# A change to a kernel

A Trainium2 kernel in Tile. Each change is traced through the code before it is run; then its result is given, and at the end why.

## The inputs

From the reference program:

~~~python
D_MODEL = 2048
BATCH = 1
SEQ = 256
DEPTH = 1
N_HEADS = 16
N_KV_HEADS = 4
HEAD_DIM = 128
ROPE_DIM = HEAD_DIM // 4
ROPE_THETA = 500000.0
IDX_HEADS = 16
IDX_DIM = 64
IDX_ROPE_DIM = IDX_DIM // 4
TOPK_MAX = 256
Q_BLOCK = 128
D_INNER = 2 * D_MODEL
SSM_HEAD_DIM = 64
SSM_HEADS = D_INNER // SSM_HEAD_DIM
SSM_GROUPS = 8
SSM_STATE = 128
CONV_WIDTH = 4
CHUNK = 128
CONV_CH = D_INNER + 2 * SSM_GROUPS * SSM_STATE
D_FF = 5504
LN_EPS = 1e-5
RMS_EPS = 1e-5
DEEPNORM_ALPHA = (2 * DEPTH) ** 0.25
DEEPNORM_BETA = (8 * DEPTH) ** -0.25
IN_WIDTHS = (N_HEADS * HEAD_DIM, N_KV_HEADS * HEAD_DIM, N_KV_HEADS * HEAD_DIM,
             IDX_HEADS * IDX_DIM, IDX_DIM, IDX_HEADS,
             D_INNER, CONV_CH, SSM_HEADS, 2 * D_MODEL)
W_IN_TOTAL = sum(IN_WIDTHS)
kernel_name = "hybrid_dsa_mamba2_macaron_deepnorm"
_first_inputs = setup_inputs
~~~

The reference program's inputs, by name, type and shape:

~~~text
x: float32 [1, 256, 2048]
ln1_g: float32 [1, 2048]
ln1_b: float32 [1, 2048]
ffn1_w_gu: float32 [1, 2048, 11008]
ffn1_w_down: float32 [1, 5504, 2048]
w_in: float32 [1, 2048, 18576]
conv_w: float32 [1, 4, 6144]
conv_b: float32 [1, 6144]
dt_bias: float32 [1, 64]
A_log: float32 [1, 64]
D_skip: float32 [1, 64]
ssm_norm_w: float32 [1, 4096]
w_o_attn: float32 [1, 2048, 2048]
w_o_ssm: float32 [1, 4096, 2048]
w_out: float32 [1, 2048, 2048]
ln2_g: float32 [1, 2048]
ln2_b: float32 [1, 2048]
ffn2_w_gu: float32 [1, 2048, 11008]
ffn2_w_down: float32 [1, 5504, 2048]
ln3_g: float32 [1, 2048]
ln3_b: float32 [1, 2048]
~~~

## The kernel

This version passes the check below. Parts that the changes do not touch are left out, as marked.

~~~python
import math
from contextlib import ExitStack
import numpy as np
import concourse.bass as bass
import concourse.tile as tile
from concourse import mybir
from concourse._compat import with_exitstack
F32 = mybir.dt.float32
FR = mybir.dt.float32r
I32 = mybir.dt.int32
AF = mybir.ActivationFunctionType
ALU = mybir.AluOpType
AX = mybir.AxisListType
P = 128
S = 256
NT = 2
D = 2048
DC = D // P
# ... lines 19 to 22 left out
NH = 64
N_HEADS = 16
N_KV = 4
IDX_HEADS = 16
N_TOP = 64
ALPHA = 2.0 ** 0.25
LN_EPS = 1e-5
RMS_EPS = 1e-5
NEG_CAUSAL = -2.0e38
NEG_TAKEN = -3.0e38
# ... lines 33 to 39 stand in the diff
B0 = XS0 + DI
C0 = B0 + 1024
DT0 = C0 + 1024
GA0 = DT0 + NH
GS0 = GA0 + D
def _r(a, n):
    return np.arange(a, a + n)
def _gu_cols():
    out = []
    for b in range(0, DFF, 256):
        n = min(256, DFF - b)
        out.append(np.concatenate([_r(b, n), _r(DFF + b, n)]))
# ... lines 52 to 54 left out
def _in_cols():
# ... lines 56 to 59 left out
    blocks["ga"] = [_r(GA0 + c, 512) for c in range(0, D, 512)]
    blocks["gs"] = [_r(GS0 + c, 512) for c in range(0, D, 512)]
    ssd = []
    for g in range(G):
        ssd.append(np.concatenate([_r(B0 + 128 * g, 128), _r(C0 + 128 * g, 128)]))
        ssd.append(_r(XS0 + 512 * g, 512))
        ssd.append(_r(Z0 + 512 * g, 512))
    blocks["ssd"] = ssd
    return blocks
IN_ORDER = ("att", "ga", "ssd", "gs")
def _chunks(nk, n, lead=False):
# ... lines 71 to 77 left out
def _offsets(cols, nk):
    offs, at = [], 0
# ... lines 80 to 84 left out
    def __init__(self, w, off, nk, n, act, done, name, start=None, lead=False):
        self.w, self.off, self.nk, self.n, self.act, self.done, self.name = w, off, nk, n, act, done, name
        self.start, self.lead = start, lead
@with_exitstack
def hybrid_layer(ctx: ExitStack, tc: tile.TileContext, A, out, dbg=None):
# ... lines 90 to 92 left out
    slots = ctx.enter_context(tc.tile_pool(name="slots", bufs=8))
    rawp = ctx.enter_context(tc.tile_pool(name="rawp", bufs=3))
    splitp = ctx.enter_context(tc.tile_pool(name="splitp", bufs=4))
    tmp = ctx.enter_context(tc.tile_pool(name="tmp", bufs=1))
    psg = ctx.enter_context(tc.tile_pool(name="psg", bufs=4, space=bass.MemoryType.PSUM))
    psa = ctx.enter_context(tc.tile_pool(name="psa", bufs=4, space=bass.MemoryType.PSUM))
    dram = ctx.enter_context(tc.tile_pool(name="dram", bufs=1, space=bass.MemoryType.DRAM))
    ctx.enter_context(tc.manual_schedule())
    uid = [0]
    def nm(s):
        uid[0] += 1
        return f"{s}_{uid[0]}"
    def slot(shape, dt=F32, name="slot"):
        return slots.tile(shape, dt, name=nm(name), tag="slot")
    def unit(i, shape=(P, 512), dt=F32):
        return tmp.tile(list(shape), dt, name=nm(f"u{i}"), tag=f"u{i}")
    def aux(shape=(P, 512)):
        return psa.tile(list(shape), F32, name=nm("aux"), tag="aux")
# ... lines 111 to 115 left out
    rows = consts.tile([P, 192], F32, name="rows")
    ident = cst[:, 0:128]
    tri = cst[:, 128:256]
    negT = cst[:, 256:384]
    lnp = par[:, 0:64].rearrange("p (k c) -> p k c", k=4)
    norm_w = par[:, 64:96]
# ... lines 122 to 129 stand in the diff
                try:
                    next(ch[0])
# ... lines 132 to 143 stand in the diff
            ck = pc["chunk"]
            raw = rawp.tile([P, CHUNK], F32, name=nm("raw"), tag="raw")
            nc.sync.dma_start(raw[:, :ck * n], bass.AP(tensor=job.w.tensor,
                                                       offset=job.w.offset + job.off + k0 * n * P,
# ... lines 148 to 164 stand in the diff
        for c0, cn in _chunks(job.nk, job.n, job.lead):
            for k0 in range(c0, c0 + cn, pk):
                pieces.append(dict(job=job, k0=k0, nk=min(pk, c0 + cn - k0), chunk=cn if k0 == c0 else 0))
        job.count = len(pieces) - job.first
    def begin(j):
        j.ps = [psg.tile([P, 512], F32, name=nm("ps"), tag="ps") for _ in range(NT)]
        if j.start:
            fast.append(j.start())
    def mm(i, tset):
        pc = pieces[i]
        j = pc["job"]
        for kk in range(pc["nk"]):
            kc = pc["k0"] + kk
            hi, lo = j.act(kc)
            st, sp = kc == 0, kc == j.nk - 1
            for t in tset:
                o = j.ps[t][:, :j.n]
                xh, xl = hi[:, t * P:(t + 1) * P], lo[:, t * P:(t + 1) * P]
                nc.tensor.matmul(o, xh, pc["hi"][:, kk, :], start=st, stop=False, skip_group_check=True)
                nc.tensor.matmul(o, xh, pc["lo"][:, kk, :], start=False, stop=False, skip_group_check=True)
# ... lines 185 to 191 stand in the diff
        for j in jobs_:
            if not skip:
                begin(j)
            run_pieces(j, skip, j.count)
            skip = 0
            j.done(j.ps)
    def rsqrt1(y, v):
        w = tmp.tile([P, 2], F32, name=nm("nw1"), tag="nw1", bufs=2)
        a = w[:, 0:1]
        nc.vector.tensor_scalar(y.bitcast(I32), v.bitcast(I32), 1, None, op0=ALU.logical_shift_right)
        nc.vector.tensor_scalar(y.bitcast(I32), y.bitcast(I32), -1.0, float(0x5F3759DF), op0=ALU.mult, op1=ALU.add)
        for _ in range(3):
            nc.vector.scalar_tensor_tensor(a, y, v, y, op0=ALU.mult, op1=ALU.mult)
            nc.vector.tensor_scalar(a, a, -0.5, 1.5, op0=ALU.mult, op1=ALU.add)
            nc.vector.tensor_mul(y, y, a)
    def ln_stats(stats, t):
        w = tmp.tile([P, 8], F32, name=nm("ve"), tag="ve", bufs=2)
        mv, var, rstd, nmr = w[:, 0:2], w[:, 2:3], w[:, 3:4], w[:, 4:5]
        nc.vector.bn_aggr(mv, stats[:, t])
        nc.vector.tensor_scalar(var, mv[:, 1:2], LN_EPS, None, op0=ALU.add)
        rsqrt1(rstd, var)
        nc.vector.scalar_tensor_tensor(nmr, mv[:, 0:1], -1.0, rstd, op0=ALU.mult, op1=ALU.mult)
# ... lines 214 to 220 stand in the diff
        def norm(t):
            jl.evac(t)
            rstd, nmr = ln_stats(stats, t)
            for c in range(4):
                cs = slice(c * 512, (c + 1) * 512)
                nc.scalar.activation(y[:, t, cs], y[:, t, cs], AF.Identity, bias=nmr, scale=rstd)
        def turn(c, t):
            pt = aux((P, 4, P))
            for k in range(4):
                nc.tensor.transpose(pt[:, k], y[:, t, (4 * c + k) * P:(4 * c + k + 1) * P], ident)
            f = unit(t, (P, 4, P))
            hi, lo = (v[:, 4 * c:4 * c + 4, t * P:(t + 1) * P] for v in (tiles["hi"], tiles["lo"]))
            for k in range(4):
                kc = 4 * c + k
                nc.vector.tensor_scalar(f[:, k], pt[:, k], lnp[:, 2 * which, kc:kc + 1],
                                        lnp[:, 2 * which + 1, kc:kc + 1], op0=ALU.mult, op1=ALU.add)
            nc.scalar.copy(hi, f)
            (nc.gpsimd if c else nc.vector).tensor_sub(lo, f, hi.bitcast(F32))
# ... lines 239 to 243 left out
        act["hi"] = tiles["hi"] = slot([P, DC, S], FR, "act_hi")
        act["lo"] = tiles["lo"] = slot([P, DC, S], FR, "act_lo")
# ... lines 246 to 248 left out
        f = jn.first
# ... lines 250 to 262 left out
        fast.append(rest())
        def store():
            for _ in range(5):
                yield
            gb = slot([P, 2, D], F32, "gb")
            r = A["lnrows"]
            nc.gpsimd.dma_start(gb, bass.AP(tensor=r.tensor, offset=r.offset + 2 * which * D,
                                            ap=[[0, P], [D, 2], [1, D]]))
            yield
            yield
            for t in range(NT):
                for cb in range(4):
                    cs = slice(cb * 512, (cb + 1) * 512)
                    nc.gpsimd.tensor_mul(y[:, t, cs], y[:, t, cs], gb[:, 0, cs])
# ... lines 277 to 283 stand in the diff
        r = {}
        def start():
            if cb == 0:
                fin["y"] = slot([P, NT, D], F32, "y")
                fin["stats"] = tmp.tile([P, NT, 4, 6], F32, name=nm("stats"), tag="stats")
            for t in range(NT):
                r[t] = unit(4 + t)
                nc.scalar.dma_start(r[t], res[t * P:(t + 1) * P, cs])
            yield
        def evac(t):
            yt = fin["y"][:, t, cs]
            nc.vector.scalar_tensor_tensor(yt, r[t], ALPHA, j.ps[t], op0=ALU.mult, op1=ALU.add)
            nc.vector.bn_stats(fin["stats"][:, t, cb, :], yt)
        def done(ps):
            def work():
                for t in range(NT):
                    evac(t)
                    yield
            fast.append(work())
        j.start, j.evac, j.done = start, evac, done
        return j
    def ffn(wgu, wdn, get_act, res):
        ht = {}
        fin = {}
        def h_tiles(q):
            if q not in ht:
                nk = min(16, FC - 16 * q)
                ht[q] = (slot([P, nk, S], FR, "h_hi"), slot([P, nk, S], FR, "h_lo"))
            return ht[q]
        def gu_done(b, w):
# ... lines 314 to 327 stand in the diff
                        for t in range(NT):
                            nc.tensor.transpose(pt[:, ff, t * P:(t + 1) * P], hs[t][:, ff * P:(ff + 1) * P], ident)
                    kc = 2 * b
# ... lines 331 to 336 stand in the diff
        def h_act(kc):
            hi, lo = ht[kc // 16]
            return hi[:, kc % 16], lo[:, kc % 16]
        jobs_ = []
        for b, (off, nk, n) in enumerate(_offsets(_gu_cols(), DC)):
            jobs_.append(Gemm(wgu, off, nk, n, get_act, gu_done(b, n // 2), "gu"))
        for b, (off, nk, n) in enumerate(_offsets(_plain_cols(D), FC)):
            jobs_.append(with_norm(Gemm(wdn, off, nk, n, h_act, None, "dn"), b, res, fin))
        return jobs_, fin
    act = {}
    def get_act(kc):
# ... lines 348 to 354 stand in the diff
        [("qi", 12, 4, 0), ("k", 0, 2, 256)],
        [("k", 2, 2, 0), ("v", 0, 2, 256)],
        [("v", 2, 2, 0), ("q", 0, 2, 256)],
        [("q", 2, 4, 0)],
        [("q", 6, 4, 0)],
        [("q", 10, 4, 0)],
        [("q", 14, 2, 0)],
    ]
    def rope(ev, t, off, nh, hd):
# ... lines 364 to 366 left out
        u = unit(2, (P, 2, 256))
        xv = ev[:, off:off + nh * hd].rearrange("p (h d) -> p h d", d=hd)
        a = u[:, 0, :nh * rot].rearrange("p (h d) -> p h d", d=rot)
        b = u[:, 1, :nh * rot].rearrange("p (h d) -> p h d", d=rot)
        bc = lambda v, n: v[:, None, :].to_broadcast([P, nh, n])
# ... lines 372 to 375 left out
    WIDTH = {"ki": 64, "wi": 16, "dt": 64, "qi": 64, "q": 128, "k": 128, "v": 128}
    def att_done(b):
        segs = ATT_SEGS[b]
        def first():
            mx["qT"] = slot([P, N_HEADS, S], F32, "qT")
            kv = slot([P, 4096], F32, "kv")
            at = slot([P, 320], F32, "tables")
# ... lines 383 to 390 left out
        def work(ps):
            evs = []
            spans = [(off, off + nh * WIDTH[k]) for k, _, nh, off in segs if k != "v"]
            c0, c1 = min(x[0] for x in spans), max(x[1] for x in spans)
            for t in range(NT):
                ev = unit(t)
# ... lines 397 to 402 left out
                        nc.vector.tensor_copy(sm["wi"][:, t], ps[t][:, off:off + 16])
# ... lines 404 to 413 left out
            for k, h0, nh, off in segs:
                if k == "ki":
# ... lines 416 to 420 left out
                    pt = aux((P, S))
# ... lines 422 to 425 left out
                elif k in ("q", "k", "qi"):
                    dst = mx[k + "T"]
                    h, ncol = (h0 // 2, nh // 2) if k == "qi" else (h0, nh)
                    for c in range(0, ncol, 2):
                        pt = aux((P, 2, S))
# ... lines 431 to 440 left out
        def f(ps):
            if b == 0:
                first()
            fast.append(work(ps))
        return f
    def dt_work():
        w = unit(6, (P, 4, 2 * NH))
        x_ = sm["dt"].rearrange("p t h -> p (t h)")
        e, s, s2, acc = (w[:, i] for i in range(4))
        ea = sm["ea"]
        nc.vector.scalar_tensor_tensor(e, x_, -1.0, x_, op0=ALU.mult, op1=ALU.min)
        nc.scalar.activation(e, e, AF.Exp)
        nc.scalar.activation(ea, rows[:, 64:128], AF.Exp)
        yield
        nc.vector.tensor_scalar(s2, e, 2.0, None, op0=ALU.add)
# ... lines 456 to 458 left out
        nc.vector.tensor_scalar(acc, s2, 2.0 / 19, 2.0 / 17, op0=ALU.mult, op1=ALU.add)
        yield
        for k in (15, 13, 11, 9, 7, 5, 3, 1):
            nc.vector.tensor_mul(acc, acc, s2)
            nc.vector.tensor_scalar(acc, acc, 2.0 / k, None, op0=ALU.add)
# ... lines 464 to 466 left out
        nc.vector.scalar_tensor_tensor(x_, x_, 0.0, acc, op0=ALU.max, op1=ALU.add)
        dta = w[:, 0].rearrange("p (t h) -> p t h", t=NT)
        for t in range(NT):
            nc.vector.scalar_tensor_tensor(dta[:, t], sm["dt"][:, t], -1.0, ea, op0=ALU.mult, op1=ALU.mult)
        yield
        pa = aux((P, 3, NH))
        for t in range(NT):
# ... lines 474 to 479 stand in the diff
        nc.vector.tensor_scalar(ea, ea, 0.25, None, op0=ALU.mult)
        nc.vector.tensor_scalar(x_, x_, 0.5, None, op0=ALU.mult)
        nc.vector.tensor_scalar(sm["dh"], rows[:, 128:192], 0.5, None, op0=ALU.mult)
        yield
        pt = aux((P, NT, P))
        for t in range(NT):
            nc.tensor.transpose(pt[:NH, t], sm["a"][:, t], ident)
        at = unit(6, (P, NT, P))
        nc.scalar.copy(at[:NH], pt[:NH])
        yield
        nc.scalar.dma_start(adr.rearrange("t h l -> h t l"), at[:NH])
    def indexer():
        sc = mx["sc"] = unit(4, (P, NT, S))
        am = mx["am"] = unit(5, (P, NT, S))
        low = mx["low"]
        for t in range(NT):
            nk = (t + 1) * P
            nh = 512 // nk
            for h0 in range(0, IDX_HEADS, 2 * nh):
                lgs = [aux((P, nh, nk)) for _ in range(2)]
                for j in range(nh):
                    for o in range(2):
# ... lines 502 to 519 stand in the diff
            nc.vector.tensor_scalar(fill, low, -1.0, -NEG_CAUSAL, op0=ALU.add, op1=ALU.mult)
            nc.vector.tensor_mul(sc[:, t, dg], sc[:, t, dg], low)
            nc.vector.tensor_add(sc[:, t, dg], sc[:, t, dg], fill)
            yield
            for i in range(N_TOP // 8):
                m8 = tmp.tile([P, 8], F32, name=nm("m8"), tag="m8", bufs=2)
# ... lines 526 to 530 left out
            nc.vector.tensor_mul(am[:, t, dg], am[:, t, dg], low)
            nc.vector.tensor_scalar(am[:, t, :nk], am[:, t, :nk], -1.0, -MASKED, op0=ALU.add, op1=ALU.mult)
            yield
    def attention():
        mx["at_hi"] = slot([P, N_HEADS, S], FR, "at_hi")
        mx["at_lo"] = slot([P, N_HEADS, S], FR, "at_lo")
        todo = [(kv, t) for kv in range(N_KV) for t in range(NT)]
        live, n = [], 0
        while todo or live:
            if todo and n % 5 == 0:
                live.append(attend(*todo.pop(0)))
            n += 1
            for u in list(live):
                try:
                    next(u)
                except StopIteration:
                    live.remove(u)
            yield
    def attend(kv, t):
        scale = P ** -0.5
        nk = (t + 1) * P
        nh = 512 // nk
        ts_ = slice(t * P, nk)
        st = tmp.tile([P, 3, 4], F32, name=nm("st"), tag="st", bufs=2)
# ... lines 555 to 561 left out
        for j0, sp in sps:
# ... lines 563 to 565 left out
            pr += [p_[:, j] for j in range(nh)]
            if j0 + nh < 4:
                yield
        nc.vector.tensor_scalar(st[:, 0], st[:, 0], -scale, None, op0=ALU.mult)
        yield
        for j in range(4):
            nc.scalar.activation(pr[j], pr[j], AF.Exp, bias=st[:, 0, j:j + 1], scale=scale,
                                 accum_out=st[:, 1, j:j + 1])
        yield
        nc.vector.reciprocal(st[:, 2], st[:, 1])
        for j in range(4):
            nc.vector.tensor_scalar(pr[j], pr[j], st[:, 2, j:j + 1], None, op0=ALU.mult)
        yield
        pv, pend = None, []
        for c in range(t + 1):
            pt = aux((P, 4, P))
            for j in range(4):
                nc.tensor.transpose(pt[:, j], pr[j][:, c * P:(c + 1) * P], ident)
            pT = unit(4 - c, (P, 4, P))
            nc.scalar.copy(pT, pt)
            pend.append(pT)
            if c:
                pv = aux((P, 4, P))
                nc.tensor.matmul(pv, mx["V"][:, 0, kv * P:(kv + 1) * P], pend[0], start=True, stop=False)
            yield
        if pv is None:
            pv = aux((P, 4, P))
        nc.tensor.matmul(pv, mx["V"][:, t, kv * P:(kv + 1) * P], pend[t], start=t == 0, stop=True)
# ... lines 594 to 599 stand in the diff
            if cb == 0:
                mx[key] = slot([P, NT, D], F32, key)
            for t in range(NT):
                nc.scalar.activation(mx[key][:, t, cb * 512:(cb + 1) * 512], ps[t], AF.Tanh, scale=0.5)
                yield
        return lambda ps: fast.append(work(ps))
    def oa_done(cb):
        def work(ps):
            for t in range(NT):
                m = mx["ga"][:, t, cb * 512:(cb + 1) * 512]
                nc.vector.scalar_tensor_tensor(m, m, 1.0, ps[t], op0=ALU.add, op1=ALU.mult)
                yield
        return lambda ps: fast.append(work(ps))
    def os_done(cb):
        cs = slice(cb * 512, (cb + 1) * 512)
        def work(ps):
            if cb == 0:
# ... lines 617 to 697 stand in the diff
        hs = slice(8 * g, 8 * g + 8)
# ... lines 699 to 814 stand in the diff
        def f(kc):
            if name == "s":
                return mx["s_hi", kc // 16][:, kc % 16], mx["s_lo", kc // 16][:, kc % 16]
            return mx[name + "_hi"][:, kc], mx[name + "_lo"][:, kc]
        return f
    ic = _in_cols()
    gin = {k: [(A["in_" + k], o) for o in _offsets(ic[k], DC)] for k in IN_ORDER}
    def in_jobs(key, done, sel=slice(None)):
        return [Gemm(w, o[0], o[1], o[2], get_act, done(i), key) for i, (w, o) in list(enumerate(gin[key]))[sel]]
    def ssd_done(i):
        return (bc_done, x_done, z_done)[i % 3](i // 3)
    x = A["x"]
    scr1 = dram.tile([S, D], F32, name="scr1")
    scr2 = dram.tile([S, D], F32, name="scr2")
    adr = dram.tile([NT, NH, P], F32, name="adr")
    f1, fin1 = ffn(A["gu1"], A["dn1"], get_act, x)
    j_att = in_jobs("att", att_done)
    j_ga = in_jobs("ga", lambda cb: gate_done("ga", cb))
    j_gs = in_jobs("gs", lambda cb: gate_done("gs", cb))
    j_s0 = in_jobs("ssd", ssd_done, slice(0, 12))
    j_s1 = in_jobs("ssd", ssd_done, slice(12, 24))
    j_oa = plain(A["oa"], from_mx("at"), DC, oa_done)
    j_os = plain(A["os"], from_mx("s"), DI // P, os_done)
    fin2 = {}
    j_ow = plain(A["ow"], from_mx("m"), DC, lambda cb: None)
    for cb, j in enumerate(j_ow):
        with_norm(j, cb, scr1, fin2)
    f2, fin3 = ffn(A["gu2"], A["dn2"], get_act, scr2)
    f1[0].lead = True
    for js in (f1, j_att, j_ga, j_s0, j_oa, j_s1, j_gs, j_os, j_ow, f2):
# ... lines 845 to 847 left out
    xr = slot([P, DC, S], F32, "xr")
    act["hi"] = slot([P, DC, S], FR, "x_hi")
    act["lo"] = slot([P, DC, S], FR, "x_lo")
    for q in range(8):
        ks = slice(2 * q, 2 * q + 2)
        nc.sync.dma_start(xr[:, ks], A["xT"][:, ks])
# ... lines 854 to 860 stand in the diff
    def run_to_norm(js):
        run(js[:-1])
        begin(js[-1])
        run_pieces(js[-1], 0, js[-1].count - 2)
    run_to_norm(f1)
    boundary(f1[-1], j_att[0], fin1, 0, scr1)
    run(j_att[1:])
    run(j_ga)
    run(j_s0)
    run(j_oa)
# ... lines 871 to 876 stand in the diff
    run(f2[1:-1])
    jl = f2[-1]
    begin(jl)
    gb = slot([P, 2, D], F32, "gb")
# ... lines 881 to 887 stand in the diff
        jl.evac(t)
        rstd, nmr = ln_stats(fin3["stats"], t)
        for cb in range(4):
            cs = slice(cb * 512, (cb + 1) * 512)
            yt = y[:, t, cs]
            nc.scalar.activation(yt, yt, AF.Identity, bias=nmr, scale=rstd)
            nc.vector.tensor_mul(yt, yt, gb[:, 0, cs])
            (nc.gpsimd if cb % 2 else nc.vector).tensor_add(yt, yt, gb[:, 1, cs])
            nc.sync.dma_start(out[t * P:(t + 1) * P, cs], yt)
    for t in range(NT):
        for i in range(len(pieces) - 4, len(pieces)):
            mm(i, [t])
        finish(t)
def pack(w, cols, lead=False):
    nk = w.shape[0] // P
    out = []
    for b, c in enumerate(cols):
# ... lines 905 to 907 left out
def _consts():
# ... lines 909 to 914 left out
    for at, rot in ((512, 32), (640, 16)):
        inv = (1.0 / (500000.0 ** (np.arange(0, rot, 2, dtype=np.float32) / np.float32(rot)))).astype(np.float32)
        ang = np.arange(S, dtype=np.float32)[:, None] * inv[None, :]
        cs, sn = np.cos(ang).astype(np.float32), np.sin(ang).astype(np.float32)
# ... lines 919 to 944 left out
def kernel(**inputs):
# ... lines 946 to 948 left out
    arrays, args = {}, {}
    for name, a in layout(inputs).items():
        arrays[f"in_{name}_dram"] = a
        args[name] = nc.dram_tensor(f"in_{name}_dram", a.shape, mybir.dt.from_np(a.dtype), kind="ExternalInput").ap()
# ... lines 953 to 957 left out
~~~

## The check

Each version is built for the chip and then run in the instruction-level simulator with its race detector on. The run must end, and the outputs must be finite and agree with the reference within bounds. A version can fail by a data race, a semaphore race, a deadlock, NaN or inf, wrong values, a read of memory that it has not written, or a refusal by the build. The simulator fills memory that was never written with NaN and refuses most reads of bytes that still belong to an earlier tile. Tile gives a tile its slot at its first write; tiles of one tag take their slots in the order in which the code first writes them, while other ready work may be reordered; a deadlock over slots is found when the kernel is built.

## Change 1, to the kernel above

~~~diff
--- before.py
+++ after.py
@@ -33,7 +33,6 @@
 MASKED = -1.0e30
 CHUNK = 2048
 PIECE = 1024
-LOOK = 3
 Q0, K0, V0, QI0, KI0, WI0 = 0, 2048, 2560, 3072, 4096, 4160
 Z0 = 4176
 XS0 = Z0 + DI
@@ -122,8 +121,8 @@
     conv_w = par[:, 96:288].rearrange("p (c j) -> p c j", j=4)
     conv_b = par[:, 288:336]
     pieces = []
-    state = {"split": 0}
-    fast, slow = [], []
+    state = {"hi": 0, "lo": 0}
+    fast, slow, side = [], [], []
     def step():
         for ch in (fast, slow):
             while ch:
@@ -132,12 +131,17 @@
                     break
                 except StopIteration:
                     ch.pop(0)
+        for g in list(side):
+            try:
+                next(g)
+            except StopIteration:
+                side.remove(g)
     def drain(ch):
         while ch:
             for _ in ch[0]:
                 pass
             ch.pop(0)
-    def split_piece(i):
+    def high(i):
         pc = pieces[i]
         job, k0, nk, n = pc["job"], pc["k0"], pc["nk"], pc["job"].n
         if pc["chunk"]:
@@ -148,17 +152,23 @@
                                                        ap=[[ck * n, P], [1, ck * n]]))
             state["raw"], state["raw_k0"] = raw, k0
         a = (k0 - state["raw_k0"]) * n
-        src = state["raw"][:, a:a + nk * n]
+        pc["src"] = state["raw"][:, a:a + nk * n]
         hi = splitp.tile([P, PIECE], FR, name=nm("hi"), tag="hi")
+        nc.scalar.copy(hi[:, :nk * n], pc["src"])
+        pc["hi"] = hi[:, :nk * n].rearrange("p (k n) -> p k n", n=n)
+    def low_(i):
+        pc = pieces[i]
+        n, nk = pc["job"].n, pc["nk"]
         lo = splitp.tile([P, PIECE], FR, name=nm("lo"), tag="lo")
-        nc.scalar.copy(hi[:, :nk * n], src)
-        nc.vector.tensor_sub(lo[:, :nk * n], src, hi[:, :nk * n].bitcast(F32))
-        pc["hi"] = hi[:, :nk * n].rearrange("p (k n) -> p k n", n=n)
         pc["lo"] = lo[:, :nk * n].rearrange("p (k n) -> p k n", n=n)
-    def split_to(i):
-        while state["split"] <= min(len(pieces) - 1, i):
-            split_piece(state["split"])
-            state["split"] += 1
+        nc.vector.tensor_sub(pc["lo"], pc["src"].rearrange("p (k n) -> p k n", n=n), pc["hi"].bitcast(F32))
+    def split_to(ih, il):
+        while state["hi"] <= min(len(pieces) - 1, ih):
+            high(state["hi"])
+            state["hi"] += 1
+        while state["lo"] <= min(len(pieces) - 1, il):
+            low_(state["lo"])
+            state["lo"] += 1
     def add_job(job):
         pk = PIECE // job.n
         job.first = len(pieces)
@@ -185,7 +195,7 @@
                 nc.tensor.matmul(o, xl, pc["hi"][:, kk, :], start=False, stop=sp, skip_group_check=True)
     def run_pieces(j, a, b):
         for i in range(j.first + a, j.first + b):
-            split_to(i + (LOOK if i > j.first + 2 or not a else LOOK - 1))
+            split_to(i + 3, i + 2)
             step()
             mm(i, range(NT))
     def run(jobs_, skip=0):
@@ -214,7 +224,7 @@
         return rstd, nmr
     def boundary(jl, jn, fin, which, scratch):
         n = jl.first + jl.count
-        split_to(n + 1)
+        split_to(n + 1, n + 1)
         drain(fast)
         y, stats = fin["y"], fin["stats"]
         tiles = {}
@@ -277,7 +287,7 @@
                     nc.gpsimd.tensor_add(y[:, t, cs], y[:, t, cs], gb[:, 1, cs])
                     yield
                 nc.gpsimd.dma_start(scratch[t * P:(t + 1) * P, :], y[:, t, :])
-        slow.append(store())
+        side.append(store())
         run([jn], skip=2)
     def with_norm(j, cb, res, fin):
         cs = slice(cb * 512, (cb + 1) * 512)
@@ -314,14 +324,13 @@
             def f(ps):
                 nf = w // P
                 def work():
-                    hs = []
+                    hs = [unit(t, (P, 256)) for t in range(NT)]
                     for t in range(NT):
-                        s_ = unit(t, (P, 256))
-                        nc.scalar.activation(s_[:, :w], ps[t][:, :w], AF.Silu)
-                        h = unit(2 + t, (P, 256))
-                        nc.vector.scalar_tensor_tensor(h[:, :w], s_[:, :w], 0.5, ps[t][:, w:2 * w], op0=ALU.mult,
-                                                       op1=ALU.mult)
-                        hs.append(h)
+                        nc.scalar.activation(hs[t][:, :w], ps[t][:, :w], AF.Silu)
+                    yield
+                    for t in range(NT):
+                        nc.vector.scalar_tensor_tensor(hs[t][:, :w], hs[t][:, :w], 0.5, ps[t][:, w:2 * w],
+                                                       op0=ALU.mult, op1=ALU.mult)
                     yield
                     pt = aux((P, 2, S))
                     for ff in range(nf):
@@ -331,6 +340,7 @@
                     hi, lo = h_tiles(kc // 16)
                     k_ = slice(kc % 16, kc % 16 + nf)
                     nc.scalar.copy(hi[:, k_], pt[:, :nf])
+                    yield
                     nc.vector.tensor_sub(lo[:, k_], pt[:, :nf], hi[:, k_].bitcast(F32))
                 fast.append(work())
             return f
@@ -348,7 +358,7 @@
         return act["hi"][:, kc], act["lo"][:, kc]
     mx = {}
     sm = {n: consts.tile(sh, F32, name="sm_" + n) for n, sh in dict(
-        wi=[P, NT, IDX_HEADS], dt=[P, NT, NH], a=[P, NT, NH], wx=[P, NH], ea=[P, NH], dh=[P, NH]).items()}
+        wi=[P, NT, IDX_HEADS], dt=[P, NT, NH], a=[P, NT, NH], wx=[P, NH], ea=[P, NH], dh=[P, NH], na=[P, NT, NH]).items()}
     ATT_SEGS = [
         [("ki", 0, 1, 0), ("wi", 0, 1, 64), ("dt", 0, 1, 80), ("qi", 0, 4, 144)],
         [("qi", 4, 8, 0)],
@@ -474,6 +484,7 @@
             nc.tensor.matmul(pa[:, t], tri, dta[:, t], start=True, stop=True)
         nc.tensor.matmul(pa[:, 2], tri[:, 127:128].to_broadcast([P, P]), dta[:, 0], start=True, stop=True)
         nc.scalar.copy(sm["a"], pa[:, 0:2])
+        nc.scalar.mul(sm["na"], pa[:, 0:2], -1.0)
         nc.vector.tensor_sub(sm["wx"], pa[:, 2], sm["a"][:, 0])
         nc.scalar.activation(sm["wx"], sm["wx"], AF.Exp)
         nc.scalar.activation(ea, sm["a"][:, 1], AF.Exp)
@@ -502,18 +513,21 @@
                         hp = slice(64 * o, 64 * o + 64)
                         nc.tensor.matmul(lgs[o][:, j], mx["qiT"][hp, h0 // 2 + j, t * P:(t + 1) * P],
                                          mx["kiT"][hp, :nk], start=True, stop=True)
+                rs = [unit((3, 6)[o], (P, nh, nk)) for o in range(2)]
                 for o in range(2):
-                    r = unit((3, 6)[o], (P, nh, nk))
-                    nc.scalar.activation(r, lgs[o], AF.Relu, scale=64 ** -0.5 * IDX_HEADS ** -0.5)
+                    nc.scalar.activation(rs[o], lgs[o], AF.Relu, scale=64 ** -0.5 * IDX_HEADS ** -0.5)
+                yield
+                for o in range(2):
                     for j in range(nh):
                         h = h0 + 2 * j + o
                         w = sm["wi"][:, t, h:h + 1]
                         if h == 0:
-                            nc.vector.tensor_scalar(sc[:, t, :nk], r[:, j], w, None, op0=ALU.mult)
+                            nc.vector.tensor_scalar(sc[:, t, :nk], rs[o][:, j], w, None, op0=ALU.mult)
                         else:
-                            nc.vector.scalar_tensor_tensor(sc[:, t, :nk], r[:, j], w, sc[:, t, :nk], op0=ALU.mult,
-                                                           op1=ALU.add)
-                    yield
+                            nc.vector.scalar_tensor_tensor(sc[:, t, :nk], rs[o][:, j], w, sc[:, t, :nk],
+                                                           op0=ALU.mult, op1=ALU.add)
+                    if o == 0:
+                        yield
             dg = slice(t * P, nk)
             row = sc[:, t, :nk]
             fill = unit(6, (P, P))
@@ -594,6 +608,7 @@
         yield
         hi, lo = mx["at_hi"][:, 4 * kv:4 * kv + 4, ts_], mx["at_lo"][:, 4 * kv:4 * kv + 4, ts_]
         nc.scalar.copy(hi, pv)
+        yield
         nc.vector.tensor_sub(lo, pv, hi.bitcast(F32))
     def gate_done(key, cb):
         def work(ps):
@@ -617,81 +632,76 @@
                 mx["m_hi"] = slot([P, DC, S], FR, "m_hi")
                 mx["m_lo"] = slot([P, DC, S], FR, "m_lo")
             for t in range(NT):
-                m, g = mx["ga"][:, t, cs], mx["gs"][:, t, cs]
+                g = mx["gs"][:, t, cs]
                 nc.vector.scalar_tensor_tensor(g, g, 1.0, ps[t], op0=ALU.add, op1=ALU.mult)
-                (nc.gpsimd if t == 0 else nc.vector).tensor_add(m, m, g)
-                yield
+            yield
+            for t in range(NT):
+                m = mx["ga"][:, t, cs]
+                (nc.gpsimd if t == 0 else nc.vector).tensor_add(m, m, mx["gs"][:, t, cs])
+            yield
+            low = None
             for c in range(4 * cb, 4 * cb + 4, 2):
                 pt = aux((P, 2, S))
                 for i in range(2):
                     for t in range(NT):
                         nc.tensor.transpose(pt[:, i, t * P:(t + 1) * P],
                                             mx["ga"][:, t, (c + i) * P:(c + i + 1) * P], ident)
+                if low:
+                    low()
                 hi, lo = mx["m_hi"][:, c:c + 2], mx["m_lo"][:, c:c + 2]
                 nc.scalar.mul(hi, pt, 0.5)
-                nc.vector.scalar_tensor_tensor(lo, pt, 0.5, hi.bitcast(F32), op0=ALU.mult, op1=ALU.subtract)
-                yield
+                low = lambda lo=lo, pt=pt, hi=hi: nc.vector.scalar_tensor_tensor(
+                    lo, pt, 0.5, hi.bitcast(F32), op0=ALU.mult, op1=ALU.subtract)
+                yield
+            low()
         return lambda ps: fast.append(work(ps))
     zz = {}
     bct = {}
-    def conv2(pt, cts, dst):
-        a = unit(2, (P, 2, S))
+    def conv_steps(evs, c0, cts, dst, a):
+        pt = aux((P, 2, S))
+        for i in range(2):
+            for t in range(NT):
+                nc.tensor.transpose(pt[:, i, t * P:(t + 1) * P], evs[t][:, (c0 + i) * P:(c0 + i + 1) * P], ident)
         for i, ct in enumerate(cts):
             nc.scalar.activation(a[:, i], pt[:, i], AF.Identity, bias=conv_b[:, ct:ct + 1],
                                  scale=conv_w[:, ct, 3:4])
-        for i, ct in enumerate(cts):
-            for j in (2, 1, 0):
-                d = 3 - j
-                nc.vector.scalar_tensor_tensor(a[:, i, d:], pt[:, i, :S - d], conv_w[:, ct, j:j + 1], a[:, i, d:],
-                                               op0=ALU.mult, op1=ALU.add)
-            if i == 0:
-                yield
+        yield
+        for n, (j, i) in enumerate(((2, 0), (2, 1), (1, 0), (1, 1), (0, 0), (0, 1))):
+            d, ct = 3 - j, cts[i]
+            nc.vector.scalar_tensor_tensor(a[:, i, d:], pt[:, i, :S - d], conv_w[:, ct, j:j + 1], a[:, i, d:],
+                                           op0=ALU.mult, op1=ALU.add)
+            if n == 2:
+                yield
+        yield
         nc.scalar.activation(dst, a, AF.Tanh, scale=0.5)
         yield
         nc.vector.scalar_tensor_tensor(dst, dst, 1.0, a, op0=ALU.add, op1=ALU.mult)
-    def ssd_evac(ps, n):
-        evs = []
-        for t in range(NT):
-            ev = unit(t)
-            nc.scalar.copy(ev[:, :n], ps[t][:, :n])
-            evs.append(ev)
-        return evs
-    def to_channels(evs, c0):
-        pt = aux((P, 2, S))
-        for i in range(2):
-            for t in range(NT):
-                nc.tensor.transpose(pt[:, i, t * P:(t + 1) * P], evs[t][:, (c0 + i) * P:(c0 + i + 1) * P], ident)
-        return pt
+        yield
     def bc_done(g):
         def work(ps):
             if "ssd" not in mx:
                 mx["ssd"] = slot([P, 8, 512], F32, "ssd")
-            evs = ssd_evac(ps, 256)
+            ev = unit(3, (P, NT, 256))
+            for t in range(NT):
+                nc.scalar.copy(ev[:, t], ps[t][:, :256])
             bct[g] = mx["ssd"][:, 6 + g % 2].rearrange("p (c s) -> p c s", c=2)
             yield
-            pt = to_channels(evs, 0)
-            yield from conv2(pt, (32 + g, 40 + g), bct[g])
+            yield from conv_steps([ev[:, t] for t in range(NT)], 0, (32 + g, 40 + g), bct[g], unit(2, (P, 2, S)))
         return lambda ps: fast.append(work(ps))
     def x_done(g):
-        def work(ps):
-            evs = ssd_evac(ps, 512)
-            slow.append(ssd(g, evs))
-            yield
-        return lambda ps: fast.append(work(ps))
+        return lambda ps: side.append(ssd(g, ps))
     def z_done(g):
         def work(ps):
             zz[g] = mx["ssd"][:, 4:6]
             for t in range(NT):
                 nc.scalar.activation(zz[g][:, t], ps[t], AF.Tanh, scale=0.5)
+            yield
+            for t in range(NT):
                 nc.vector.scalar_tensor_tensor(zz[g][:, t], zz[g][:, t], 1.0, ps[t], op0=ALU.add, op1=ALU.mult)
                 yield
         return lambda ps: fast.append(work(ps))
-    def ssd(g, evs):
+    def ssd(g, ps):
         half = g // 4
-        if g % 4 == 0:
-            mx["s_hi", half] = slot([P, 16, S], FR, "s_hi")
-            mx["s_lo", half] = slot([P, 16, S], FR, "s_lo")
-        s_hi, s_lo = mx["s_hi", half], mx["s_lo", half]
         buf = mx["ssd"]
         xs = buf[:, 0:2].rearrange("p a (c s) -> p (a c) s", s=S)
         dec = buf[:, 2:4].rearrange("p a (h l) -> p (a h) l", l=P)
@@ -699,116 +709,117 @@
         h8 = lambda v: v.rearrange("p (h d) -> p h d", d=64)
         bc8 = lambda v: v[:, :, None].to_broadcast([P, 8, 64])
         tsl = [slice(t * P, (t + 1) * P) for t in range(NT)]
+        bT, cT = bct[g][:, 0], bct[g][:, 1]
         v = {}
+        def evac():
+            if g % 4 == 0:
+                mx["s_hi", half] = slot([P, 16, S], FR, "s_hi")
+                mx["s_lo", half] = slot([P, 16, S], FR, "s_lo")
+            v["ev"] = [unit(t) for t in range(NT)]
+            for t in range(NT):
+                nc.scalar.copy(v["ev"][t], ps[t])
+        def conv(q):
+            if q not in v:
+                v[q] = conv_steps(v["ev"], 2 * q, (4 * g + 2 * q, 4 * g + 2 * q + 1), xs[:, 2 * q:2 * q + 2],
+                                  unit(2 + q, (P, 2, S)))
+            next(v[q])
         def decay_load(t):
             nc.scalar.dma_start(dec, bass.AP(tensor=adr.tensor, offset=adr.offset + (t * NH + 8 * g) * P,
                                              ap=[[0, P], [P, 8], [1, P]]))
+        def decay_mask():
+            nc.gpsimd.tensor_add(dec, dec, negT[:, None, :].to_broadcast([P, 8, P]))
+        def decay_exp(t, q):
+            for j in range(4 * q, 4 * q + 4):
+                nc.scalar.activation(dec[:, j], dec[:, j], AF.Exp, bias=sm["na"][:, t, 8 * g + j:8 * g + j + 1])
         def heads(t):
             px = aux()
             for c in range(4):
                 nc.tensor.transpose(px[:, c * P:(c + 1) * P], xs[:, c, tsl[t]], ident)
-            v["xdt"], v["xd"] = unit(3), unit(4)
-            nc.vector.tensor_mul(h8(v["xdt"]), h8(px), bc8(sm["dt"][:, t, hs]))
-            nc.scalar.copy(v["xd"], px)
-            small = tmp.tile([P, 2, P], F32, name=nm("cb"), tag="k1")
+            v["xdt", t], v["xd", t] = unit(t), unit(4 + t)
+            nc.vector.tensor_mul(h8(v["xdt", t]), h8(px), bc8(sm["dt"][:, t, hs]))
+            nc.scalar.copy(v["xd", t], px)
+        def skip(t):
+            nc.gpsimd.tensor_mul(h8(v["xd", t]), h8(v["xd", t]), bc8(sm["dh"][:, hs]))
+        def cross(t):
             pcb = aux((P, 2, P))
             nc.tensor.matmul(pcb[:, 0], bT[:, tsl[t]], cT[:, tsl[t]], start=True, stop=True)
             if t == 0:
+                v["small"] = tmp.tile([P, 2, P], F32, name=nm("cb"), tag="k1")
                 nc.tensor.transpose(pcb[:, 1], bT[:, 0:P], ident)
-                v["btok"] = small[:, 1]
-                nc.scalar.copy(small[:, 1], pcb[:, 1])
-            v["cb"] = small[:, 0]
-            nc.scalar.mul(v["cb"], pcb[:, 0], 0.25)
-        def seg(t, q):
-            for j in range(4 * q, 4 * q + 4):
-                nc.vector.scalar_tensor_tensor(dec[:, j], dec[:, j], sm["a"][:, t, 8 * g + j:8 * g + j + 1], negT,
-                                               op0=ALU.subtract, op1=ALU.add)
-        def expo(q):
-            nc.scalar.activation(dec[:, 4 * q:4 * q + 4], dec[:, 4 * q:4 * q + 4], AF.Exp)
-        def mix(q):
-            dq = dec[:, 4 * q:4 * q + 4]
-            nc.gpsimd.tensor_mul(dq, dq, v["cb"][:, None, :].to_broadcast([P, 4, P]))
-        def diag():
-            py = aux()
+                nc.scalar.copy(v["small"][:, 1], pcb[:, 1])
+            nc.scalar.mul(v["small"][:, t], pcb[:, 0], 0.25)
+        def weigh():
+            v["xw"] = unit(6)
+            nc.gpsimd.tensor_mul(h8(v["xw"]), h8(v["xdt", 0]), bc8(sm["wx"][:, hs]))
+        def mix(t):
+            nc.gpsimd.tensor_mul(dec, dec, v["small"][:, t, None, :].to_broadcast([P, 8, P]))
+        def to_state():
+            pst = aux()
+            nc.tensor.matmul(pst, v["small"][:, 1], v["xw"], start=True, stop=True)
+            v["st"] = unit(7)
+            nc.scalar.copy(v["st"], pst)
+        def diag(t):
+            v["py"] = aux()
             for h in range(8):
-                nc.tensor.matmul(py[:, h * 64:(h + 1) * 64], dec[:, h], v["xdt"][:, h * 64:(h + 1) * 64], start=True,
-                                 stop=True, skip_group_check=True)
-            v["y"] = unit(6)
-            nc.vector.tensor_add(v["y"], py, v["xd"])
+                nc.tensor.matmul(v["py"][:, h * 64:(h + 1) * 64], dec[:, h], v["xdt", t][:, h * 64:(h + 1) * 64],
+                                 start=True, stop=True, skip_group_check=True)
+        def add_diag(t):
+            nc.vector.tensor_add(v["xd", t], v["py"], v["xd", t])
+        def from_state():
+            po = aux()
+            nc.tensor.matmul(po, cT[:, tsl[1]], v["st"], start=True, stop=True)
+            v["yo"] = unit(6)
+            nc.vector.tensor_mul(h8(v["yo"]), h8(po), bc8(sm["ea"][:, hs]))
+        def add_state():
+            nc.gpsimd.tensor_add(v["xd", 1], v["xd", 1], v["yo"])
+        def gate(t):
+            nc.gpsimd.tensor_mul(v["xd", t], v["xd", t], zz[g][:, t])
+        def square(t):
+            v["rs"] = tmp.tile([P, 4], F32, name=nm("rs"), tag="rs", bufs=2)
+            nc.scalar.activation(unit(6), v["xd", t], AF.Square, accum_out=v["rs"][:, 0:1])
         def rms():
-            rs = tmp.tile([P, 2], F32, name=nm("rs"), tag="rs", bufs=2)
-            nc.scalar.activation(unit(5), v["y"], AF.Square, accum_out=rs[:, 0:1])
-            nc.vector.tensor_scalar(rs[:, 0:1], rs[:, 0:1], 1.0 / (4 * 512), RMS_EPS, op0=ALU.mult, op1=ALU.add)
-            rsqrt1(rs[:, 1:2], rs[:, 0:1])
-            nc.vector.tensor_scalar(v["y"], v["y"], rs[:, 1:2], 0.5, op0=ALU.mult, op1=ALU.mult)
-        def put(t):
-            pt = aux((P, 4, P))
+            x_, y, a = (v["rs"][:, i:i + 1] for i in range(3))
+            nc.vector.tensor_scalar(x_, x_, 1.0 / (4 * 512), RMS_EPS, op0=ALU.mult, op1=ALU.add)
+            nc.vector.tensor_scalar(y.bitcast(I32), x_.bitcast(I32), 1, None, op0=ALU.logical_shift_right)
+            nc.vector.tensor_scalar(y.bitcast(I32), y.bitcast(I32), -1.0, float(0x5F3759DF), op0=ALU.mult,
+                                    op1=ALU.add)
+            for it in range(3):
+                nc.gpsimd.tensor_mul(a, y, y)
+                nc.gpsimd.tensor_mul(a, a, x_)
+                nc.gpsimd.tensor_scalar(a, a, -0.5, 1.5, op0=ALU.mult, op1=ALU.add)
+                nc.gpsimd.tensor_mul(y, y, a)
+            nc.gpsimd.tensor_scalar(y, y, 0.5, None, op0=ALU.mult)
+            v["r"] = y
+        def normed(t):
+            nc.scalar.mul(v["xd", t], v["xd", t], v["r"])
+        def put_hi(t):
+            v["yt"] = aux((P, 4, P))
             for c in range(4):
-                nc.tensor.transpose(pt[:, c], v["y"][:, c * P:(c + 1) * P], ident)
+                nc.tensor.transpose(v["yt"][:, c], v["xd", t][:, c * P:(c + 1) * P], ident)
+            for c in range(4):
+                nc.scalar.activation(mx["s_hi", half][:, 4 * (g % 4) + c, tsl[t]], v["yt"][:, c], AF.Identity,
+                                     scale=norm_w[:, 4 * g + c:4 * g + c + 1])
+        def put_lo(t):
             for c in range(4):
                 k = 4 * (g % 4) + c
-                nw = norm_w[:, 4 * g + c:4 * g + c + 1]
-                nc.scalar.activation(s_hi[:, k, tsl[t]], pt[:, c], AF.Identity, scale=nw)
-                nc.vector.scalar_tensor_tensor(s_lo[:, k, tsl[t]], pt[:, c], nw, s_hi[:, k, tsl[t]].bitcast(F32),
+                nc.vector.scalar_tensor_tensor(mx["s_lo", half][:, k, tsl[t]], v["yt"][:, c],
+                                               norm_w[:, 4 * g + c:4 * g + c + 1],
+                                               mx["s_hi", half][:, k, tsl[t]].bitcast(F32),
                                                op0=ALU.mult, op1=ALU.subtract)
-        decay_load(0)
-        for q in range(2):
-            pt = to_channels(evs, 2 * q)
-            yield from conv2(pt, (4 * g + 2 * q, 4 * g + 2 * q + 1), xs[:, 2 * q:2 * q + 2])
-        bT, cT = bct[g][:, 0], bct[g][:, 1]
-        yield
-        heads(0)
-        nc.gpsimd.tensor_mul(h8(v["xd"]), h8(v["xd"]), bc8(sm["dh"][:, hs]))
-        xw = unit(5)
-        nc.gpsimd.tensor_mul(h8(xw), h8(v["xdt"]), bc8(sm["wx"][:, hs]))
-        seg(0, 0)
-        expo(0)
-        yield
-        seg(0, 1)
-        expo(1)
-        mix(0)
-        yield
-        mix(1)
-        pst = aux()
-        nc.tensor.matmul(pst, v["btok"], xw, start=True, stop=True)
-        st = unit(7)
-        nc.scalar.copy(st, pst)
-        yield
-        diag()
-        yield
-        while g not in zz:
-            yield
-        nc.gpsimd.tensor_mul(v["y"], v["y"], zz[g][:, 0])
-        decay_load(1)
-        y0 = v["y"]
-        heads(1)
-        nc.gpsimd.tensor_mul(h8(v["xd"]), h8(v["xd"]), bc8(sm["dh"][:, hs]))
-        yield
-        v["y"] = y0
-        rms()
-        yield
-        put(0)
-        seg(1, 0)
-        expo(0)
-        yield
-        seg(1, 1)
-        expo(1)
-        mix(0)
-        po = aux()
-        nc.tensor.matmul(po, cT[:, tsl[1]], st, start=True, stop=True)
-        yield
-        mix(1)
-        yo = unit(5)
-        nc.vector.tensor_mul(h8(yo), h8(po), bc8(sm["ea"][:, hs]))
-        yield
-        diag()
-        nc.vector.tensor_add(v["y"], v["y"], yo)
-        yield
-        nc.gpsimd.tensor_mul(v["y"], v["y"], zz[g][:, 1])
-        yield
-        rms()
-        yield
-        put(1)
+        plan = (
+            (0, evac), (1, decay_load, 0), (1, conv, 0), (2, conv, 0), (2, conv, 1), (3, conv, 0), (3, conv, 1),
+            (3, decay_mask), (4, conv, 0), (4, conv, 1), (5, conv, 0), (5, decay_exp, 0, 0), (5, conv, 1),
+            (6, conv, 1), (7, decay_exp, 0, 1), (8, heads, 0), (8, cross, 0), (9, mix, 0), (9, heads, 1),
+            (9, weigh), (10, skip, 0), (11, to_state), (11, diag, 0), (12, add_diag, 0), (12, cross, 1),
+            (12, decay_load, 1), (13, gate, 0), (14, square, 0), (14, decay_mask), (15, rms), (15, decay_exp, 1, 0),
+            (16, decay_exp, 1, 1), (17, mix, 1), (17, from_state), (18, normed, 0), (18, skip, 1), (19, put_hi, 0),
+            (20, put_lo, 0), (20, diag, 1), (21, add_diag, 1), (22, add_state), (22, gate, 1), (23, square, 1),
+            (24, rms), (26, normed, 1), (27, put_hi, 1), (28, put_lo, 1))
+        for n in range(29):
+            for at, f, *args in plan:
+                if at == n:
+                    f(*args)
+            yield
     def plain(w, key_act, nk, done):
         return [Gemm(w, off, k, n, key_act, done(i), "w") for i, (off, k, n) in enumerate(_offsets(_plain_cols(D), nk))]
     def from_mx(name):
@@ -854,7 +865,7 @@
         nc.scalar.copy(act["hi"][:, ks], xr[:, ks])
         nc.vector.tensor_sub(act["lo"][:, ks], xr[:, ks], act["hi"][:, ks].bitcast(F32))
         if q < 3:
-            split_to(q)
+            split_to(q, q)
     nc.scalar.dma_start(par, A["par"])
     r = A["rows"]
     nc.scalar.dma_start(rows, bass.AP(tensor=r.tensor, offset=r.offset, ap=[[0, P], [1, 192]]))
@@ -871,6 +882,7 @@
     run(j_s1)
     run(j_gs)
     drain(slow)
+    drain(side)
     run(j_os)
     run_to_norm(j_ow)
     boundary(j_ow[-1], f2[0], fin2, 1, scr2)
@@ -881,7 +893,7 @@
     r = A["lnrows"]
     nc.scalar.dma_start(gb, bass.AP(tensor=r.tensor, offset=r.offset + 4 * D, ap=[[0, P], [D, 2], [1, D]]))
     run_pieces(jl, 0, jl.count - 4)
-    split_to(len(pieces))
+    split_to(len(pieces), len(pieces))
     drain(fast)
     y = fin3["y"]
     def finish(t):
~~~

### Trace

1. Hunks in order.
 - `LOOK` goes; `state` gets "hi"/"lo" counters; `side` is a new list, and `step()` advances every generator in it.
 - `split_piece` becomes `high` (ACT, tag "hi") and `low_` (DVE, tag "lo"); `split_to` takes two limits.
 - `store()` moves from `slow` to `side`.
 - FFN: gating in place in u0/u1, and more yields.
 - `sm["na"]` is new. The indexer takes u3 and u6 in pairs; `attend` gains a yield.
 - `os_done` is regrouped; `conv_steps` replaces `conv2`; `bc_done` uses u3 and u2.
 - `ssd` becomes a 29-step plan in `side`, touching u0 to u7, "k1", "rs", "aux" and the `mx["ssd"]` slot. `drain(side)` follows `j_gs`.

2. Splits. At piece i, `split_to(i + 3, i + 2)` writes hi(i+3). With bufs=4 it takes the slot of hi(i-1), whose last reader, mm(i-1), is already in the code. First trip: hi 0..3, lo 0..2. After a boundary, skip=2 begins at piece n+2, which writes hi(n+5) over hi(n+1); the boundary has to consume n and n+1, and its matmul lines are left out. The last call reaches L-1 with four pieces unread, which fits four slots. `pc["src"]` is read by `low_` one piece after `high`; with three raw buffers of mostly two pieces each, the raw tile is still held. This holds.

3. FFN and indexer. `hs[t]` is written by Silu and then multiplied in place. `fast` is serial, so the next job's u0/u1 come later. In the indexer, each u3/u6 pair is read through the second yield before the next pair is made. `na` is written from `pa[:, 0:2]` beside `sm["a"]`, before any `decay_exp`. All close.

4. `conv_steps` yields five times: after the activation, after three taps, after six taps, after tanh, after the final product. The plan calls q=0 at 1,2,3,4,5 and q=1 at 2,3,4,5,6, five each, so no StopIteration escapes. `xs` is complete at 5 and 6, and `heads` reads it at 8.

5. Does ssd(g+1) overlap ssd(g) badly? A group has 4 + 8 + 8 = 20 pieces, so within `j_s0` and within `j_s1` g+1's step 0 falls on g's step 20, with g first in `side`.
 - u1: `diag(1)` at 20 reads `xdt,1`, then g+1's evac writes u1 in the same step, later in the code.
 - dec: the last read is `diag(1)` at 20; the next load is at 21.
 - u4: `xd,0` ends at 19; the next write is at 28. u5: ends at 27; next at 29.
 - u6: xw 9..11, square 14, yo 17..22, square 23.
 - k1: `small[:, 1]` feeds `to_state` at 11 and is overwritten at 12; the next tile comes at 28.
 - bc(g+1) runs at 12..17 in u3 and u2, free since 6.
 The units close on order.

6. zz: z ends with step 7, its work runs at 8, 9 and 10, and `gate(0)` reads at 13. `gate(1)` reads at 22; the next group's tanh writes at 28. The arithmetic matches: `exp(dec + negT - a)`, and the 0.5 of the rms is folded into `r`. The small rms products on GpSimd use SBUF only, and every GpSimd operand in the plan is in SBUF. This is legal.

7. Does `slow` still hold attention when ssd(0) starts? The lines that append attention to `slow` (431 to 440) are left out, so this stays open and the verdict does not lean on it.

8. Slots: tag "slot", bufs=8. Live tiles after `j_s1`: act_hi, act_lo (read by `j_gs`), ga, ssd, s_hi and s_lo for half 0, s_hi and s_lo for half 1. That is 8. at_hi/at_lo ended with `j_oa`; qT and kv ended with attention. The ninth is `mx[key] = slot([P, NT, D], F32, key)` for "gs", first written by `nc.scalar.activation(mx[key][:, t, ...], ps[t], AF.Tanh, scale=0.5)`. It can only take the slot of `mx["ssd"]`, since s and ga live on to `j_os` and act is read by the remaining gs jobs.

9. When is gs written, against the last use of `mx["ssd"]`? With ssd(7) counted from its step 0, z(7) covers steps 0 to 7 and the first gs job steps 8 to 15. Its `gate_done` work runs at step 16, from `fast`, ahead of `side`.
 The old code: convolutions take 0 to 4, heads 5, `diag` 8, `heads(1)` 9, `rms` 10, `put(0)` 11, `mix(1)` 13, `diag` 14, the gate with `zz[g][:, 1]` 15. Its last use of the ssd slot is at 15, one step before gs.
 The new plan still uses the slot at `(16, decay_exp, 1, 1)`, `(17, mix, 1)`, `from_state` at 17 (through `cT`), `(20, diag, 1)` and `(22, gate, 1)`, all after the gs write.

10. Does that close a cycle? At step 16 the ACT order is the gs Tanh, then `decay_exp(1, 1)` on dec, which lies in `mx["ssd"]`. The Tanh needs that slot released. The release needs `decay_exp`, `mix(1)`, `diag(1)` and `gate(1)`. `decay_exp` stands behind the Tanh on ACT, and the Trainium skill states that ScalarE's queue is strict FIFO. Under `tc.manual_schedule()` with code order kept, the Tanh waits for work behind itself. Only if the builder lifts ready ACT work over the waiting Tanh does it resolve: the third gs job then waits for PSUM at step 24, but `diag(1)` at 20 stands ahead of it on PE, so nothing else blocks.

11. `os_done`: `low()` is held one step behind its hi write, and the last is called after the loop. `drain(side)` comes before `run(j_os)`, so s_lo is complete there. This closes.

12. Weighing. Values, units, splits and PSUM order hold as far as printed. The one fault is the ninth slot: gs is first written at step 16 while the ssd slot is needed to step 22, with ACT work of that slot behind the Tanh. The forecast is a slot deadlock found at build, uncertain only in how freely the builder reorders ACT.

Verdict before the run: it deadlocks (chance of passing: 29 in 100).

### Result

The version deadlocked.

~~~text
DeadlockException: Deadlock detected!
Tile gs_2082_13123 (needed by I-13124, InstActivation from kernel.py::618) is waiting for a slot of tag 'slot' of pool 'slots' (bufs=8); all of that tag's slots are held by act_hi_796_4973, act_lo_797_4974, ga_1184_7124, s_hi_1316_7941, s_hi_1754_10915, s_lo_1317_7942, s_lo_1755_10916, ssd_1290_7783.
Tile raw_2102_13276 (needed by I-13277, InstDMACopy from kernel.py::150) is waiting for a slot of tag 'raw' of pool 'rawp' (bufs=3); all of that tag's slots are held by raw_2083_13141, raw_2090_13183, raw_2097_13239.
If the tiles on a line above must be live at the same time, raise bufs= for their tag or give some of them another tag.
  line 966, in kernel: with tile.TileContext(nc) as tc:
~~~

## Trying a fix

Steps 8 to 10 found it: `gs_2082_13123` is the ninth tile for eight slots, and its ScalarE write precedes later uses of `ssd_1290_7783`. The raw line follows from that stall. Group 7 must be written out before `j_gs`, with its z work drained first for `gate(0)`.

~~~diff
--- before.py
+++ after.py
@@ -881,7 +881,8 @@
     run(j_oa)
     run(j_s1)
+    drain(fast)
+    drain(side)
     run(j_gs)
     drain(slow)
-    drain(side)
     run(j_os)
     run_to_norm(j_ow)
~~~

All uses of the ssd slot now precede the first gs write, so nothing it waits for stands behind it. `drain(fast)` sets `zz[7]` before step 13 of the plan; `drain(side)` finishes group 6 at its step 28, then group 7. Later, ga, gs, four s tiles and two m tiles make eight. The risk is a value or race fault that the build stop hid. Chance of passing: 77 in 100.

The patched version passed the check.

The run confirms that finishing group 7 before the gs jobs clears the cycle; the patched version was not run on a chip. The patch cures the fault for the check, at the cost of the overlap of that group's steps 8 to 28 with `j_gs`. The slot itself needs less: a gs gate write held until after `(22, gate, 1)`, a narrow place that no run tested.

## Why change 1 failed

The deciding rule: a tile that takes a used slot waits for every use of the earlier tile, so none of those uses, and no work that they wait for, may stand behind its first write on the same engine. Here the code order is kept under `manual_schedule`, which the result bears out. Before the change the order of steps protected these lines: the shorter worker last touched its buffer one step ahead of the first gs write.

On a chip. The build stops while the instructions are being ordered, so no program exists and nothing reaches a chip.

The trace in hindsight. The forecast was right, and for the right cause. Steps 8 to 10 decided it, and the counts they rest on stand when recounted: the eight live tiles, the 4 + 8 + 8 pieces per group of step 5, the old last use at 15 and the plan's uses at 16, 17, 20 and 22.

Step 10 left open whether the builder would lift ready ACT work over the Tanh; the result settles that it did not. Step 7 rested on left-out lines, and naming 431 to 440 as the place that appends to `slow` was a guess. The patched version leaves those lines as they were and passed, so the doubt did not matter there. The trace named no second fault, and the passing run showed none.

To carry over. When a change stretches a worker over more steps, recount the last use of each tile it holds against the first write of the next tile of that tag, where the tag is full. Check whether that write stands ahead, on the same engine, of work that must free the slot.
